# Vector-engine waits before the low half of the transposed low-rank activations in the mixer

A Trainium2 kernel in raw Bass, reviewed for correctness before it was run.

## The reference

~~~python
import math
import jax, jax.numpy as jnp
from jax import lax
import numpy as np
D_MODEL = 1024
BATCH = 1
SEQ = 256
DEPTH = 2
A_HEADS = 8
A_HEAD_DIM = 64
A_ROT_DIM = A_HEAD_DIM // 4
A_WIDTH = A_HEADS * A_HEAD_DIM
MOBA_BLOCK = 256
MOBA_TOPK = 3
MOBA_Q_CHUNK = 16
B_HEADS = 8
B_NOPE_DIM = 64
B_ROPE_DIM = 32
B_QK_DIM = B_NOPE_DIM + B_ROPE_DIM
B_V_DIM = 64
B_WIDTH = B_HEADS * B_V_DIM
B_Q_RANK = 384
B_KV_RANK = 256
ATTN_Q_BLOCK = 128
ROPE_THETA = 500000.0
N_BRANCH = 2
EPS = 1e-6
NEG = -1e30
D_FF = 2816
N_EXPERTS = 8
EXPERT_TOPK = 2
N_DENSE = (DEPTH + 1) // 2
N_MOE = DEPTH // 2
IN_SPLITS = (A_WIDTH, A_WIDTH, A_WIDTH, B_Q_RANK, B_KV_RANK, B_ROPE_DIM, N_BRANCH * D_MODEL)
IN_WIDTH = sum(IN_SPLITS)
SPLIT_IDX = tuple(int(v) for v in np.cumsum(IN_SPLITS)[:-1])
kernel_name = "hybrid_moba_mla_gated_moe_block"
def rms_norm(x, g):
    xf = x.astype(jnp.float32)
    y = xf * lax.rsqrt(jnp.mean(xf * xf, axis=-1, keepdims=True) + EPS)
    return (y * g.astype(jnp.float32)).astype(x.dtype)
def rope_tables(seq, rot_dim):
    inv = ROPE_THETA ** (-jnp.arange(0, rot_dim, 2, dtype=jnp.float32) / rot_dim)
    ang = jnp.arange(seq, dtype=jnp.float32)[:, None] * inv[None, :]
    return jnp.cos(ang), jnp.sin(ang)
def apply_rope(x, cos, sin):
    xf = x.astype(jnp.float32)
    x1, x2 = jnp.split(xf, 2, axis=-1)
    return jnp.concatenate([x1 * cos - x2 * sin, x2 * cos + x1 * sin], axis=-1).astype(x.dtype)
def rope_slice(x, start, rot_dim, cos, sin):
    return jnp.concatenate([x[..., :start],
                            apply_rope(x[..., start:start + rot_dim], cos, sin),
                            x[..., start + rot_dim:]], axis=-1)
def moba_attention(q, k, v):
    b, h, s, dh = q.shape
    nb = -(-s // MOBA_BLOCK)
    pad = nb * MOBA_BLOCK - s
    kp = jnp.pad(k, ((0, 0), (0, 0), (0, pad), (0, 0))).reshape(b, h, nb, MOBA_BLOCK, dh)
    vp = jnp.pad(v, ((0, 0), (0, 0), (0, pad), (0, 0))).reshape(b, h, nb, MOBA_BLOCK, dh)
    k_mean = jnp.mean(kp.astype(jnp.float32), axis=3)
    pos = jnp.arange(s)
    q_blk = pos // MOBA_BLOCK
    gate = jnp.einsum('bhsd,bhnd->bhsn', q.astype(jnp.float32), k_mean)
    past = jnp.arange(nb)[None, :] < q_blk[:, None]
    gate = jnp.where(past, gate, -jnp.inf)
    topk = min(MOBA_TOPK, nb)
    _, sel = lax.top_k(gate, topk)
    own = jnp.broadcast_to(q_blk.astype(sel.dtype), (b, h, s))[..., None]
    sel = jnp.concatenate([sel, own], axis=-1)
    n_slot = topk + 1
    r = jnp.arange(n_slot)
    slot_ok = (r[None, :] == topk) | (r[None, :] < q_blk[:, None])
    base = (jnp.arange(b)[:, None] * h + jnp.arange(h)[None, :]) * nb
    flat_idx = base[:, :, None, None].astype(sel.dtype) + sel
    k_flat = kp.reshape(b * h * nb, MOBA_BLOCK, dh)
    v_flat = vp.reshape(b * h * nb, MOBA_BLOCK, dh)
    nc = s // MOBA_Q_CHUNK
    c = MOBA_Q_CHUNK
    to_chunks = lambda t: t.reshape(b, h, nc, c, *t.shape[3:]).transpose(2, 0, 1, 3, *range(4, t.ndim + 1))
    q_c = to_chunks(q)
    fidx_c = to_chunks(flat_idx)
    sel_c = to_chunks(sel)
    ok_c = slot_ok.reshape(nc, c, n_slot)
    t_c = pos.reshape(nc, c)
    scale = 1.0 / math.sqrt(dh)
    p_off = jnp.arange(MOBA_BLOCK)
    def chunk_fn(args):
        qc, fidx, selc, okc, tc = args
        kg = jnp.take(k_flat, fidx, axis=0)
        vg = jnp.take(v_flat, fidx, axis=0)
        sc = jnp.einsum('bhcd,bhcrpd->bhcrp', qc, kg,
                        preferred_element_type=jnp.float32) * scale
        kpos = selc[..., None] * MOBA_BLOCK + p_off
        valid = okc[None, None, :, :, None] & (kpos <= tc[None, None, :, None, None])
        sc = jnp.where(valid, sc, NEG)
        pr = jax.nn.softmax(sc.reshape(b, h, c, -1), axis=-1).reshape(sc.shape)
        return jnp.einsum('bhcrp,bhcrpd->bhcd', pr.astype(vg.dtype), vg)
    out = lax.map(chunk_fn, (q_c, fidx_c, sel_c, ok_c, t_c))
    return out.transpose(1, 2, 0, 3, 4).reshape(b, h, s, dh)
def causal_attention(q, k, v):
    b, h, s, d = q.shape
    nq = s // ATTN_Q_BLOCK
    q_b = q.reshape(b, h, nq, ATTN_Q_BLOCK, d).transpose(2, 0, 1, 3, 4)
    kpos = jnp.arange(s)
    scale = 1.0 / math.sqrt(d)
    def blk(args):
        qc, i = args
        sc = jnp.einsum('bhqd,bhkd->bhqk', qc, k, preferred_element_type=jnp.float32) * scale
        qpos = i * ATTN_Q_BLOCK + jnp.arange(ATTN_Q_BLOCK)
        sc = jnp.where(kpos[None, :] <= qpos[:, None], sc, NEG)
        pr = jax.nn.softmax(sc, axis=-1)
        return jnp.einsum('bhqk,bhkd->bhqd', pr.astype(v.dtype), v)
    out = lax.map(blk, (q_b, jnp.arange(nq)))
    return out.transpose(1, 2, 0, 3, 4).reshape(b, h, s, -1)
def token_mixer(x, attn_norm, w_in, moba_qn, moba_kn, cq_norm, w_uq, ckv_norm, w_ukv,
                mla_qn, mla_kn, w_br_a, w_br_b, w_out):
    b, s, _ = x.shape
    hn = rms_norm(x, attn_norm)
    proj = hn @ w_in
    qa, ka, va, cq, ckv, kr, gates = jnp.split(proj, SPLIT_IDX, axis=-1)
    heads = lambda t, n: t.reshape(b, s, n, -1).transpose(0, 2, 1, 3)
    cos_a, sin_a = rope_tables(s, A_ROT_DIM)
    qa = rope_slice(rms_norm(heads(qa, A_HEADS), moba_qn), 0, A_ROT_DIM, cos_a, sin_a)
    ka = rope_slice(rms_norm(heads(ka, A_HEADS), moba_kn), 0, A_ROT_DIM, cos_a, sin_a)
    va = heads(va, A_HEADS)
    ya = moba_attention(qa, ka, va)
    ya = ya.transpose(0, 2, 1, 3).reshape(b, s, A_WIDTH)
    cos_b, sin_b = rope_tables(s, B_ROPE_DIM)
    qb = heads(rms_norm(cq, cq_norm) @ w_uq, B_HEADS)
    kv = heads(rms_norm(ckv, ckv_norm) @ w_ukv, B_HEADS)
    k_nope, vb = jnp.split(kv, [B_NOPE_DIM], axis=-1)
    k_rope = jnp.broadcast_to(kr[:, None], (b, B_HEADS, s, B_ROPE_DIM))
    kb = jnp.concatenate([k_nope, k_rope], axis=-1)
    qb = rope_slice(rms_norm(qb, mla_qn), B_NOPE_DIM, B_ROPE_DIM, cos_b, sin_b)
    kb = rope_slice(rms_norm(kb, mla_kn), B_NOPE_DIM, B_ROPE_DIM, cos_b, sin_b)
    yb = causal_attention(qb, kb, vb)
    yb = yb.transpose(0, 2, 1, 3).reshape(b, s, B_WIDTH)
    g_a, g_b = jnp.split(gates, 2, axis=-1)
    merged = jax.nn.sigmoid(g_a) * (ya @ w_br_a) + jax.nn.sigmoid(g_b) * (yb @ w_br_b)
    return merged @ w_out
def swiglu(h, w_gu, w_down):
    g, u = jnp.split(h @ w_gu, 2, axis=-1)
    return (jax.nn.silu(g) * u) @ w_down
def moe_swiglu(h, router_w, w_gu, w_down):
    logits = jnp.einsum('bsd,de->bse', h, router_w, preferred_element_type=jnp.float32)
    top_v, top_i = lax.top_k(logits, EXPERT_TOPK)
    probs = jax.nn.softmax(top_v, axis=-1)
    gate = jnp.einsum('bsk,bske->bse', probs,
                      jax.nn.one_hot(top_i, N_EXPERTS, dtype=jnp.float32))
    y = jnp.zeros_like(h)
    for e in range(N_EXPERTS):
        y = y + gate[..., e:e + 1].astype(h.dtype) * swiglu(h, w_gu[e], w_down[e])
    return y
def setup_inputs(seed: int = 0) -> dict:
    key = jax.random.key(seed)
    ks = jax.random.split(key, 24)
    f32 = jnp.float32
    def w(k, shape, fan_in):
        return jax.random.normal(k, shape, f32) * (fan_in ** -0.5)
    def g(k, shape):
        return 1.0 + 0.1 * jax.random.normal(k, shape, f32)
    return {
        "x": jax.random.normal(ks[0], (BATCH, SEQ, D_MODEL), f32),
        "attn_norm": g(ks[1], (DEPTH, D_MODEL)),
        "w_in": w(ks[2], (DEPTH, D_MODEL, IN_WIDTH), D_MODEL),
        "moba_q_norm": g(ks[3], (DEPTH, A_HEAD_DIM)),
        "moba_k_norm": g(ks[4], (DEPTH, A_HEAD_DIM)),
        "mla_cq_norm": g(ks[5], (DEPTH, B_Q_RANK)),
        "w_uq": w(ks[6], (DEPTH, B_Q_RANK, B_HEADS * B_QK_DIM), B_Q_RANK),
        "mla_ckv_norm": g(ks[7], (DEPTH, B_KV_RANK)),
        "w_ukv": w(ks[8], (DEPTH, B_KV_RANK, B_HEADS * (B_NOPE_DIM + B_V_DIM)), B_KV_RANK),
        "mla_q_norm": g(ks[9], (DEPTH, B_QK_DIM)),
        "mla_k_norm": g(ks[10], (DEPTH, B_QK_DIM)),
        "w_branch_a": w(ks[11], (DEPTH, A_WIDTH, D_MODEL), A_WIDTH),
        "w_branch_b": w(ks[12], (DEPTH, B_WIDTH, D_MODEL), B_WIDTH),
        "w_out": w(ks[13], (DEPTH, D_MODEL, D_MODEL), D_MODEL),
        "ffn_norm": g(ks[14], (DEPTH, D_MODEL)),
        "dense_w_gate_up": w(ks[15], (N_DENSE, D_MODEL, 2 * D_FF), D_MODEL),
        "dense_w_down": w(ks[16], (N_DENSE, D_FF, D_MODEL), D_FF),
        "router_w": w(ks[17], (N_MOE, D_MODEL, N_EXPERTS), D_MODEL),
        "expert_w_gate_up": w(ks[18], (N_MOE, N_EXPERTS, D_MODEL, 2 * D_FF), D_MODEL),
        "expert_w_down": w(ks[19], (N_MOE, N_EXPERTS, D_FF, D_MODEL), D_FF),
    }
def reference(x, attn_norm, w_in, moba_q_norm, moba_k_norm, mla_cq_norm, w_uq, mla_ckv_norm,
              w_ukv, mla_q_norm, mla_k_norm, w_branch_a, w_branch_b, w_out, ffn_norm,
              dense_w_gate_up, dense_w_down, router_w, expert_w_gate_up, expert_w_down):
    for l in range(DEPTH):
        x = x + token_mixer(x, attn_norm[l], w_in[l], moba_q_norm[l], moba_k_norm[l],
                            mla_cq_norm[l], w_uq[l], mla_ckv_norm[l], w_ukv[l],
                            mla_q_norm[l], mla_k_norm[l], w_branch_a[l], w_branch_b[l], w_out[l])
        h = rms_norm(x, ffn_norm[l])
        if l % 2 == 0:
            x = x + swiglu(h, dense_w_gate_up[l // 2], dense_w_down[l // 2])
        else:
            x = x + moe_swiglu(h, router_w[l // 2], expert_w_gate_up[l // 2], expert_w_down[l // 2])
    return x
_drawn_inputs = setup_inputs
def setup_inputs(seed=0):
    import zlib
    import numpy as np
    out = dict(_drawn_inputs(seed))
    spreads = {}
    factors = {}
    for name, (base, spread) in spreads.items():
        noise = np.random.default_rng([zlib.crc32(name.encode()), seed]).standard_normal(out[name].shape)
        drawn = base * np.exp(spread * noise) if base else spread * noise
        out[name] = __import__('jax').numpy.asarray(drawn.astype(out[name].dtype))
    for name, factor in factors.items():
        out[name] = (out[name] * factor).astype(out[name].dtype)
    return out
~~~

## The kernel before

This version failed with a data race:

~~~text
PsumBankConflict: PSUM bank conflict (core 0): DVE READ(ps4) and the earlier Activation READ(ps4) both use PSUM bank 4, partitions 0-31, and nothing orders them: the earlier instruction is Activation instruction #58 and engine DVE is only synchronized with Activation instructions through #57. Two engines may not access one 2048-byte PSUM bank within the same 32-partition quadrant at the same time, reads included and whether or not their bytes overlap (here partitions 0-127 on Activation and 0-127 on DVE): the bank is one single-ported RAM per partition and the hardware does not arbitrate. On trn2 the NEFF runs to completion and NRT reports TRAINIUM_NC_ERROR_TYPE_PSUM_COLLISION (NRT_EXEC_COMPLETED_WITH_ERR, code 1004), a colliding read can return corrupted data and a colliding Activation or DVE write is mostly dropped; measured for every pairing of a PE write, an Activation read or write and a DVE read or write in one block, clean across quadrants and across banks. Order the two with a semaphore wait, or put them on different banks. (neuron-cc's scheduler fences such pairs, in a pass concourse does not run; Tile serializes the accesses to each PSUM bank.)
Prior Instruction I-6736 : ACT Activation out=[dt.float32r@lowT_hi_49_set+256:[[1280, 128], [1, 256]]] in=[dt.float32@ps4_set+256:[[512, 128], [1, 256]], 0, dt.float32@gcol_set+33:[[42, 128], [1, 1]], 0] func=ActivationFunctionType.Identity  update:S[lowT_hi_set]++1
[cut]
~~~

Parts that the change does not touch are left out, as marked.

~~~python
import math
from contextlib import ExitStack
import numpy as np
import concourse.bass as bass
from concourse import mybir
F32 = mybir.dt.float32
F32R = mybir.dt.float32r
I32 = mybir.dt.int32
ALU = mybir.AluOpType
ACT = mybir.ActivationFunctionType
AX_X = mybir.AxisListType.X
P = 128
D = 1024
T = 256
NT = T // P
DT = D // P
DEPTH = 2
EPS = 1e-6
NEG = -1e30
THETA = 500000.0
HEADS = 8
A_DIM, A_ROT = 64, 16
B_NOPE, B_ROT, B_V = 64, 32, 64
B_DIM = B_NOPE + B_ROT
WIDTH = HEADS * A_DIM
Q_RANK, KV_RANK = 384, 256
LOW = Q_RANK + KV_RANK + B_ROT
OFF_Q, OFF_K, OFF_V, OFF_LOW = 0, WIDTH, 2 * WIDTH, 3 * WIDTH
OFF_GATE = OFF_LOW + LOW
DFF = 2816
NEXP, TOPK = 8, 2
CAP = 128
PASSES = -(-T // CAP)
ITEMS = NEXP * PASSES
FF_W = (512, 512, 512, 512, 384, 384)
FF_AT = (0, 512, 1024, 1536, 2048, 2432)
FF = len(FF_W)
BLOCKS = tuple(w // P for w in FF_W)
UNIT = 2048
SPLIT = 4
RAW = 3
E_RAW = 9
PER_ITEM = 6 * FF
# ... lines 44 to 59 left out
UNITS = mixer_units(0) + dense_units() + mixer_units(1)
U = {key[:3]: u for u, key in enumerate(UNITS)}
SIZE = [key[3] for key in UNITS]
NU = len(UNITS)
# ... lines 64 to 85 left out
CONST = {}
# ... lines 87 to 92 left out
NCONST = _at
# ... lines 94 to 130 left out
def trunk(nc, a, out, h_rows, acc):
# ... lines 132 to 192 left out
    LAST = {"low": lambda l, n: n == 3 and ("ckv", l, 1), "q": lambda l, n: n == 1 and ("q", l, 1),
# ... lines 194 to 202 left out
    with ExitStack() as ctx:
        def sb(name, shape, dt=F32):
            return ctx.enter_context(nc.sbuf_tensor(name, shape, dt))
        def sem(name):
            return ctx.enter_context(nc.semaphore(name))
# ... lines 208 to 212 left out
        ps = [ctx.enter_context(nc.psum_tensor(f"ps{b}", [P, 512], F32)) for b in range(8)]
# ... lines 214 to 221 left out
        MIX_COLS = 20224
# ... lines 223 to 331 left out
        low_scaled = sem("low_scaled")
        lowT_hi_set = sem("lowT_hi_set")
        kr_placed = sem("kr_placed")
        sq_ready = sem("sq_ready")
# ... lines 336 to 397 left out
        GN = {"attn": DT, "ffn": DT, "cq": 3, "ckv": 2}
        GL = 2 * DT + 5
# ... lines 400 to 402 left out
        NORM_GAIN = ((0, "attn"), (0, "ffn"), (1, "attn"))
        GAIN_ROW_DMAS = 4
# ... lines 405 to 493 left out
        def _(pe):
# ... lines 495 to 526 left out
            def mixer(l):
# ... lines 528 to 564 left out
                pe.wait_ge(low_scaled, 4 * (l + 1))
                for j, rs in enumerate(((0, 1), (2,), (3, 4))):
                    t_ = tile["lowT", l, j]
                    start(t_)
                    for n, r in enumerate(rs):
                        for t in range(NT):
                            last = pe.transpose(ps[t_.bank][:, (2 * n + t) * P:(2 * n + t + 1) * P],
# ... lines 572 to 944 left out
        def _(act):
# ... lines 946 to 983 left out
            def mixer(l):
# ... lines 985 to 992 left out
                for w, name in enumerate("qk"):
# ... lines 994 to 1001 left out
                    hi(u0 + 9 + 2 * w)
                for j, rs in enumerate(((0, 1), (2,), (3, 4))):
                    t_ = tile["lowT", l, j]
                    full(t_)
                    for n, r in enumerate(rs):
                        g = gain(l, "cq", r) if r < 3 else gain(l, "ckv", r - 3)
                        act.mul(lowT[0][:, r, :], ps[t_.bank][:, n * T:(n + 1) * T], g).then_inc(lowT_hi_set, 1)
                hi(u0 + 12)
                hi(u0 + 13)
# ... lines 1011 to 1130 left out
                copy_out(xT[:, 0:4, t * P:(t + 1) * P], t_, view(t_.bank, 4, P))
            def copy_high_e(i, p, first=False):
                n = unit_no(i, p)
                r, q, m = (p if first and p < 4 else p - 2) % E_RAW, split_of(p, first), unit_size(p)
                act.wait_ge(unit_in[r], loads_of(i, p))
                if isinstance(n, int) and n < SPLIT:
                    act.wait_ge(*unit_use(NU - SPLIT + n))
                else:
                    act.wait_ge(e_used, n + (1 - SPLIT))
                act.copy(w_hi[q][:, 0:m], e_raw[raw_of(p, first)][:, 0:m]).then_inc(e_hi_ready, 1)
            square(0, 0)
            square(0, 1)
            hi(0)
            at = 0
            for w, n in (("moba_q_norm", A_DIM), ("moba_k_norm", A_DIM), ("mla_q_norm", B_DIM), ("mla_k_norm", B_DIM)):
                act.dma_start(g_heads[:, :, at:at + n], a[w].partition_broadcast(P)).then_inc(heads_in, 16)
                at += n
            act.dma_start(router[:, :, :], a["router_w"][0].rearrange("(k p) e -> p k e", p=P)).then_inc(router_in, 16)
            act.wait_ge(gcol_set, 1)
            hT_high(0, 0)
            hi(1)
            hi(2)
            hT_high(0, 1)
            hi(3)
            mixer(0)
            square(1, 0)
            hi(29)
            hi(30)
            hT_high(1, 0)
            hi(31)
            hi(32)
            square(1, 1)
            hT_high(1, 1)
            dense()
            square(2, 0)
            hi(67)
            hT_high(2, 0)
            square(2, 1)
            hi(68)
            hT_high(2, 1)
            mixer(1)
            square(3, 0)
            copy_high_e(0, 0, True)
            copy_high_e(0, 1, True)
            turned_x(0)
            copy_high_e(0, 2, True)
            turned_x(1)
            square(3, 1)
            for t in range(NT):
                act.wait_ge(h_gained, t + 1)
                act.dma_start(h_rows[t * P:(t + 1) * P, :], h[:, t, :]).then_inc(h_out, 16)
            act.dma_start(acc[0:T, :].rearrange("(t p) c -> p t c", p=P), x[:, :, :]).then_inc(acc_in, 16)
            act.dma_start(acc[T:T + CAP, :], x[:, 0, :]).then_inc(acc_in, 16)
            act.wait_ge(route_ready, 1)
            act.activation(r16[4], r16[1], ACT.Exp).then_inc(route_exp, 1)
            copy_high_e(0, 3, True)
            def gathered(i):
                for g in range(2):
                    act.wait_ge(gath_done, i * 2 + (g + 1))
                    act.copy(eT[0][:, 4 * g:4 * g + 4, :], view(6 + g, 4, CAP)).then_inc(gath_hi, 1)
            def silu_e(i, j, first):
                act.wait_ge(e_used, unit_no(i, up_at(j) + 1) + 1)
                if not (first and j == 0):
                    act.wait_ge(hid_done, i * FF + j)
                act.activation(e_act[:, 0:FF_W[j]], ps[0][:, 0:FF_W[j]], ACT.Silu).then_inc(e_silu, 1)
            def turned_high_e(no, blocks):
                act.wait_ge(turn_done, no)
                act.copy(e_hidT[0][:, 0:blocks, :], view(2, blocks, CAP)).then_inc(e_turned_hi, 1)
            def results(now, used):
                act.wait_ge(meta_now, now)
                for half in range(2):
                    act.wait_ge(e_used, used[half])
                    act.mul(y_rows[:, half * 512:(half + 1) * 512], ps[4 + half][:, :], gate_now).then_inc(y_out, 1)
            def item(i, first=False):
                order = [p for p in range(PER_ITEM) if not (first and p in (4, 5))]
                silus = {(7 if first and j == 0 else up_at(j) + 5): j for j in range(FF)}
                turns = {(9 if first and j == 0 else up_at(j) + 9): j for j in range(FF - 1)}
                for p in order:
                    if p in silus:
                        silu_e(i, silus[p], first)
                    if not (first and p < SPLIT):
                        copy_high_e(i, p, first)
                    if p == 0:
                        if not first:
                            act.wait_ge(e_used, i * PER_ITEM - 4)
                        gathered(i)
                    if p == 3 and not first:
                        turned_high_e(i * FF, BLOCKS[-1])
                    if p == 9 and not first:
                        results(i, [unit_no(i, 5) + 1] * 2)
                    if p in turns:
                        turned_high_e(i * FF + (turns[p] + 1), BLOCKS[turns[p]])
            def finish_items(i):
                for piece in range(2):
                    r, q, m = (piece - 2) % E_RAW, split_of(piece, False), unit_size(4 + piece)
                    act.wait_ge(unit_in[r], i * (16 * PER_ITEM // E_RAW) + 16 * PER_ITEM // E_RAW)
                    act.wait_ge(e_used, i * PER_ITEM + (PER_ITEM + piece - 1 - SPLIT))
                    act.copy(w_hi[q][:, 0:m], e_raw[raw_of(piece, False)][:, 0:m]).then_inc(e_hi_ready, 1)
                turned_high_e(i * FF + FF, BLOCKS[-1])
                results(i + 1, [i * PER_ITEM + (PER_ITEM - 1), i * PER_ITEM + PER_ITEM])
            item(0, True)
            with act.Fori(1, NEXP) as i:
                item(i)
            act.wait_ge(items_known, 1)
            last = act.value_load(last_item[0:1, 0:1], min_val=NEXP - 1, max_val=ITEMS - 1)
            with act.If(last > NEXP - 1):
                with act.Fori(NEXP, ITEMS) as i:
                    item(i)
            finish_items(last)
        @block.vector
        def _(dve):
            steps = [0]
            def step(ins):
                steps[0] += 1
                ins.then_inc(dve_step, 1)
                dve.wait_ge(dve_step, steps[0])
            def full(t_):
                dve.wait_ge(filled[t_.bank], t_.fill)
            def lo(u):
                q, m = u % SPLIT, SIZE[u]
                dve.wait_ge(hi_ready, u + 1)
                dve.tensor_tensor(w_lo[q][:, 0:m], raw[u % RAW][:, 0:m], w_hi[q][:, 0:m].bitcast(F32),
                                  ALU.subtract).then_inc(split, 1)
            def normed(n, t):
                dve.wait_ge(norm_rstd, 2 * n + t + 1)
                dve.tensor_scalar(h[:, t, :], x[:, t, :], rs_x[:, t:t + 1], None, ALU.mult).then_inc(h_scaled, 1)
            def hT_low(n, t):
                for g in range(2):
                    t_ = tile["hT", n, t, g]
                    dve.wait_ge(hT_hi_set, 16 * n + 8 * t + 4 * g + 4)
                    for m in range(4):
                        kt = 4 * g + m
                        cols = slice(t * P, (t + 1) * P)
                        dve.scalar_tensor_tensor(
                            out=hT_lo[:, kt, cols], in0=ps[t_.bank][:, m * P:(m + 1) * P], scalar=gain(*NORM_GAIN[n], kt),
                            in1=hT_hi[:, kt, cols].bitcast(F32), op0=ALU.mult, op1=ALU.subtract).then_inc(drained[t_.bank], 1)
            def head_pieces(l, w):
                branch_b = w >= 2
                buf = (qk_b if branch_b else qk_a)[:, w % 2, :, :]
                dim, rot = (B_DIM, B_ROT) if branch_b else (A_DIM, A_ROT)
                lo_ = B_NOPE if branch_b else 0
                name = "b" if branch_b else "a"
                heads = buf.rearrange("p t (h c) -> p (t h) c", c=dim)
                g0 = (0, A_DIM, 2 * A_DIM, 2 * A_DIM + B_DIM)[w]
                g = g_heads[:, l, g0:g0 + dim].unsqueeze(1).broadcast_to([P, NT * HEADS, dim])
                rs = rs_h[:, w, :].unsqueeze(2).broadcast_to([P, NT * HEADS, dim])
                by_head = buf.rearrange("p t (h c) -> p t h c", c=dim)
                half = rot // 2
                table = lambda s: con(f"{s}_{name}").rearrange("p (t r) -> p t r", t=NT)
                cos = table("cos").unsqueeze(2).broadcast_to([P, NT, HEADS, rot])
                sin = table("sin").unsqueeze(2).broadcast_to([P, NT, HEADS, rot])
                tmp = rot_tmp[:, 0:NT * HEADS * rot].rearrange("p (t h r) -> p t h r", t=NT, h=HEADS)
                x12 = by_head[:, :, :, lo_:lo_ + rot]
                def scale():
                    dve.wait_ge(head_rstd, 4 * l + w + 1)
                    step(dve.tensor_tensor(heads, heads, rs, ALU.mult))
                def gains():
                    step(dve.tensor_tensor(heads, heads, g, ALU.mult))
                def cross():
                    dve.tensor_tensor(tmp[:, :, :, 0:half], x12[:, :, :, half:], sin[:, :, :, 0:half], ALU.mult)
                    step(dve.tensor_tensor(tmp[:, :, :, half:], x12[:, :, :, 0:half], sin[:, :, :, half:], ALU.mult))
                def straight():
                    step(dve.tensor_tensor(x12, x12, cos, ALU.mult))
                def total():
                    step(dve.tensor_tensor(x12, x12, tmp, ALU.add))
                    dve.sem_inc(qk_normed, 1)
                return [scale, gains, cross, straight, total]
            def mixer(l):
                u0 = U["low", l, 0]
                lo(u0 + 4)
                lo(u0 + 5)
                lo(u0 + 6)
                lo(u0 + 7)
                dve.wait_ge(low_rstd, l + 1)
                for t in range(NT):
                    for j, (lo_, hi) in enumerate(((0, Q_RANK), (Q_RANK, Q_RANK + KV_RANK))):
                        t_ = tile[("cq", "ckv")[j], l, t]
                        dve.wait_ge(drained[t_.bank], t_.done)
                        dve.tensor_scalar(low[:, t, lo_:hi], low[:, t, lo_:hi], rs_low[:, 2 * t + j:2 * t + j + 1], None,
                                          ALU.mult).then_inc(low_scaled, 1)
                def sum_squares(w):
                    dve.wait_ge(sq_ready, 4 * l + w + 1)
                    dim = B_DIM if w >= 2 else A_DIM
                    dve.reduce_sum(ss_h[:, w, :], sq[w % 2][:, 0:NT * HEADS * dim].rearrange("p (h c) -> p h c", c=dim),
                                   AX_X).then_inc(sq_used, 1)
                def heads_a(w):
                    for t in range(NT):
                        t_ = tile["qk"[w], l, t]
                        dve.wait_ge(drained[t_.bank], t_.done)
                    for piece in head_pieces(l, w):
                        piece()
                lo(u0 + 8)
                sum_squares(0)
                lo(u0 + 9)
                heads_a(0)
                lo(u0 + 10)
                sum_squares(1)
                lo(u0 + 11)
                for j, rs in enumerate(((0, 1), (2,), (3, 4))):
                    t_ = tile["lowT", l, j]
                    for n, r in enumerate(rs):
                        dve.wait_ge(lowT_hi_set, 5 * l + r + 1)
                        g = gain(l, "cq", r) if r < 3 else gain(l, "ckv", r - 3)
                        dve.scalar_tensor_tensor(out=lowT[1][:, r, :], in0=ps[t_.bank][:, n * T:(n + 1) * T], scalar=g,
                                                 in1=lowT[0][:, r, :].bitcast(F32), op0=ALU.mult, op1=ALU.subtract).then_inc(
                            drained[t_.bank], 1)
                lo(u0 + 12)
                heads_a(1)
                lo(u0 + 13)
                sum_squares(2)
                lo(u0 + 14)
                lo(u0 + 15)
                lo(u0 + 16)
                sum_squares(3)
                for t in range(NT):
                    for half in range(2):
                        t_ = tile["uq", l, t, half]
                        dve.wait_ge(drained[t_.bank], t_.done)
                def softmax_max(k):
                    t_ = tile["s", l, k]
                    full(t_)
                    if k >= 2:
                        dve.wait_ge(exp_done, 16 * l + k - 1)
                    scale = (A_DIM if k < HEADS else B_DIM) ** -0.5
                    ins = dve.scalar_tensor_tensor(out=sc[:, k % 2, :], in0=ps[t_.bank][:, 0:3 * P], scalar=scale,
                                                   in1=con("mask"), op0=ALU.mult, op1=ALU.add)
                    ins.then_inc(drained[t_.bank], 1)
                    dve.wait_ge(drained[t_.bank], t_.done)
                    dve.reduce_max(row_max[:, k % 2, 0:1], sc[:, k % 2, 0:P], AX_X)
                    step(dve.reduce_max(row_max[:, k % 2, 1:2], sc[:, k % 2, P:3 * P], AX_X))
                    dve.tensor_scalar(neg_max[:, k % 2, :], row_max[:, k % 2, :], -1.0, None, ALU.mult).then_inc(max_ready, 1)
                def take_y(quad):
                    b, q = quad // 2, quad % 2
                    dve.wait_ge(exp_done, 16 * l + 4 * quad + 4)
                    inv = row_inv[:, b, :, 4 * q:4 * q + 4]
                    step(dve.reciprocal(inv, row_sum[:, b, :, 4 * q:4 * q + 4]))
                    t_ = tile["y", l, quad]
                    full(t_)
                    dve.tensor_tensor(y[:, b, :, q * T:(q + 1) * T].rearrange("p t (h c) -> p t h c", c=A_DIM),
                                      ps[t_.bank][:, :].rearrange("p (t h c) -> p t h c", t=NT, c=A_DIM),
                                      inv.unsqueeze(3).broadcast_to([P, NT, 4, A_DIM]), ALU.mult).then_inc(drained[t_.bank], 1)
                def yT_low(b):
                    for j in range(2):
                        t_ = tile["yT", l, b, j]
                        dve.wait_ge(yT_hi_set, 4 * l + 2 * b + j + 1)
                        ms = slice(4 * b + 2 * j, 4 * b + 2 * j + 2)
                        dve.tensor_tensor(yT[1][:, ms, :], view(t_.bank, 2, T), yT[0][:, ms, :].bitcast(F32),
                                          ALU.subtract).then_inc(drained[t_.bank], 1)
                pieces_b = head_pieces(l, 2) + head_pieces(l, 3)
                for k in range(16):
                    softmax_max(k)
                    for piece in pieces_b[2 * k:2 * k + 2]:
                        piece()
                    if k >= 2 and k % 2 == 0:
                        lo(u0 + 16 + k // 2)
                    if k >= 5 and (k - 5) % 4 == 0:
                        take_y((k - 5) // 4)
                    if k == 12:
                        yT_low(0)
                lo(u0 + 24)
                take_y(3)
                yT_low(1)
                def merged_low(m):
                    dve.wait_ge(merged_hi_set, DT * l + m + 1)
                    dve.tensor_tensor(merged[1][:, m, :], prod[:, m % 2, 0:T], merged[0][:, m, :].bitcast(F32),
                                      ALU.subtract).then_inc(merged_ready, 1)
                for m in range(DT):
                    t_ = tile["br", l, m]
                    full(t_)
                    dve.wait_ge(gate_ready, 4 * l + m // 2 + 1)
                    pair = prod[:, m % 2, :].rearrange("p (b c) -> p b c", b=2)
                    gates = gate.rearrange("p (b m) c -> p m b c", b=2)[:, m, :, :]
                    ins = dve.tensor_tensor(pair, view(t_.bank, 2, T), gates, ALU.mult)
                    ins.then_inc(drained[t_.bank], 1)
                    dve.wait_ge(drained[t_.bank], t_.done)
                    dve.tensor_tensor(pair[:, 0, :], pair[:, 0, :], pair[:, 1, :], ALU.add).then_inc(merged_sum, 1)
                    if m:
                        merged_low(m - 1)
                    if m in (4, 5):
                        lo(u0 + 21 + m)
                merged_low(DT - 1)
                lo(u0 + 27)
                lo(u0 + 28)
            def add_to_x(t, *key):
                for half in range(2):
                    t_ = tile[(*key, t, half)]
                    if key[0] == "dense":
                        dve.wait_ge(d_y, 2 * t + half + 1)
                    else:
                        full(t_)
                    xs = x[:, t, half * 512:(half + 1) * 512]
                    dve.tensor_tensor(xs, xs, ps[t_.bank][:, :], ALU.add).then_inc(drained[t_.bank], 1)
            def dense():
                def hidden(j, t):
                    dve.wait_ge(d_silu, 2 * j + t + 1)
                    dve.wait_ge(*unit_use(U["gu", j, 3]))
                    w = FF_W[j]
                    dve.tensor_tensor(d_hid[:, t, 0:w], d_act[:, t, 0:w], ps[2 + t][:, 0:w], ALU.mult).then_inc(d_hid_done, 1)
                def turned_low(j):
                    for t in range(NT):
                        dve.wait_ge(d_turned_hi, 2 * j + t + 1)
                        cols = slice(t * P, (t + 1) * P)
                        parts = [part_[:, 0:BLOCKS[j], cols] for part_ in d_hidT[j % 2]]
                        dve.tensor_tensor(parts[1], view((4 if j == 0 else 2) + t, BLOCKS[j], P), parts[0].bitcast(F32),
                                          ALU.subtract).then_inc(d_turned, 1)
                for u in range(U["gu", 0, 0], U["dn", FF - 1, 0]):
                    kind, j, p, _ = UNITS[u]
                    if kind == "gu" and p == 3:
                        for t in range(NT):
                            hidden(j, t)
                    if kind == "gu" and p == 1 and j == 1:
                        turned_low(0)
                    lo(u + SPLIT)
                    if kind == "dn" and p == 0:
                        turned_low(j + 1)
            def turned_x(t):
                t_ = tile["xT", t, 1]
                full(t_)
                dve.tensor_copy(xT[:, 4:8, t * P:(t + 1) * P], view(t_.bank, 4, P)).then_inc(drained[t_.bank], 1)
            def gained(t):
                dve.wait_ge(norm_rstd, 6 + t + 1)
                dve.scalar_tensor_tensor(out=h[:, t, :], in0=x[:, t, :], scalar=rs_x[:, t:t + 1], in1=g_row, op0=ALU.mult,
                                         op1=ALU.mult).then_inc(h_gained, 1)
            def low_of_unit(no, raw_, q, m):
                dve.wait_ge(e_hi_ready, no)
                dve.tensor_tensor(w_lo[q][:, 0:m], e_raw[raw_][:, 0:m], w_hi[q][:, 0:m].bitcast(F32),
                                  ALU.subtract).then_inc(e_split, 1)
            def split_low_e(i, p, first=False):
                low_of_unit(unit_no(i, p) + 1, raw_of(p, first), split_of(p, first), unit_size(p))
            dve.wait_ge(const_in, 16)
            dve.wait_ge(gcol_turned, 1)
            dve.tensor_copy(gcol[:, :], ps[7][:, 0:2 * GL]).then_inc(gcol_set, 1)
            normed(0, 0)
            lo(0)
            dve.wait_ge(gcol_set, 1)
            hT_low(0, 0)
            normed(0, 1)
            lo(1)
            lo(2)
            hT_low(0, 1)
            lo(3)
            dve.wait_ge(heads_in, 16 * 4)
            dve.wait_ge(router_in, 16)
            ffn = gcol[:, DEPTH * G0["ffn"] + DT:DEPTH * G0["ffn"] + 2 * DT]
            dve.tensor_tensor(router[:, :, :], router[:, :, :], ffn.unsqueeze(2).broadcast_to([P, DT, NEXP]),
                              ALU.mult).then_inc(router_set, 1)
            mixer(0)
            add_to_x(0, "wo", 0)
            normed(1, 0)
            lo(29)
            lo(30)
            hT_low(1, 0)
            add_to_x(1, "wo", 0)
            lo(31)
            normed(1, 1)
            lo(32)
            hT_low(1, 1)
            dense()
            add_to_x(0, "dense")
            normed(2, 0)
            lo(67)
            add_to_x(1, "dense")
            hT_low(2, 0)
            normed(2, 1)
            lo(68)
            hT_low(2, 1)
            mixer(1)
            add_to_x(0, "wo", 1)
            split_low_e(0, 0, True)
            split_low_e(0, 1, True)
            turned_x(0)
            dve.wait_ge(g_row_in, 16)
            gained(0)
            add_to_x(1, "wo", 1)
            turned_x(1)
            gained(1)
            dve.memset(route[:, 0:2, ITEMS + 1:ITEMS + 2], -1.0)
            dve.memset(route[:, 2:6, ITEMS + 1:ITEMS + 2], 0.0)
            for t in range(NT):
                dve.tensor_copy(route[:, 2 + 2 * t, 0:ITEMS + 1], con("token")[:, t:t + 1].broadcast_to([P, ITEMS + 1]))
            t_ = tile["route"]
            full(t_)
            lg, less, tmp16, chosen, ex = r16[0], r16[1], r16[2], r16[3], r16[4]
            dve.tensor_tensor(lg, view(t_.bank, NT, NEXP), rs_x.unsqueeze(2).broadcast_to([P, NT, NEXP]),
                              ALU.mult).then_inc(drained[t_.bank], 1)
            dve.wait_ge(drained[t_.bank], t_.done)
            other = lg.unsqueeze(2).broadcast_to([P, NT, NEXP, NEXP])
            own = lg.unsqueeze(3).broadcast_to([P, NT, NEXP, NEXP])
            lower = con("lower8").rearrange("p (e j) -> p e j", e=NEXP).unsqueeze(1).broadcast_to([P, NT, NEXP, NEXP])
            dve.tensor_tensor(r128[0], other, own, ALU.is_gt)
            step(dve.tensor_tensor(r128[1], other, own, ALU.is_equal))
            step(dve.tensor_tensor(r128[1], r128[1], lower, ALU.mult))
            step(dve.tensor_tensor(r128[0], r128[0], r128[1], ALU.add))
            step(dve.reduce_sum(tmp16, r128[0], AX_X))
            dve.tensor_scalar(chosen, tmp16, TOPK - 0.5, None, ALU.is_lt).then_inc(sel_bits, 1)
            step(dve.reduce_max(r2[0], lg, AX_X))
            dve.tensor_tensor(less, lg, r2[0].unsqueeze(2).broadcast_to([P, NT, NEXP]), ALU.subtract).then_inc(route_ready, 1)
            dve.wait_ge(sel_bits, 1)
            dve.wait_ge(route_exp, 1)
            step(dve.tensor_tensor(ex, ex, chosen, ALU.mult))
            step(dve.reduce_sum(r2[1], ex, AX_X))
            step(dve.reciprocal(r2[2], r2[1]))
# ... lines 1533 to 1692 left out
_INS = ["x", "attn_norm", "w_in", "moba_q_norm", "moba_k_norm", "mla_cq_norm", "w_uq", "mla_ckv_norm", "w_ukv",
        "mla_q_norm", "mla_k_norm", "w_branch_a", "w_branch_b", "w_out", "ffn_norm", "dense_w_gate_up",
        "dense_w_down", "router_w", "expert_w_gate_up", "expert_w_down"]
def build(nc, shapes):
    args = {n: nc.dram_tensor(f"in_{n}_dram", s, F32, kind="ExternalInput").ap() for n, s in shapes.items()}
    out = nc.dram_tensor("out_dram", (1, T, D), F32, kind="ExternalOutput").ap()
    h_rows = nc.dram_tensor("h_rows_dram", (T, D), F32, kind="Internal").ap()
    acc = nc.dram_tensor("acc_rows_dram", (T + CAP, D), F32, kind="Internal").ap()
# ... lines 1701 to 1711 left out
~~~

## The change

The transposed and gained cq/ckv activations are split into a rounded high part, written by the scalar engine, and a residual, written by the vector engine. Both parts are read from the same PSUM tile, which may hold two 256-column pieces. The change makes the vector engine wait once per tile, until the scalar engine has produced the high part of every piece in it. The two engines then never read one bank at the same time, while they can still overlap across different tiles.

~~~diff
--- before.py
+++ after.py
@@ -1327,10 +1327,10 @@
                 sum_squares(1)
                 lo(u0 + 11)
                 for j, rs in enumerate(((0, 1), (2,), (3, 4))):
                     t_ = tile["lowT", l, j]
+                    dve.wait_ge(lowT_hi_set, 5 * l + rs[-1] + 1)
                     for n, r in enumerate(rs):
-                        dve.wait_ge(lowT_hi_set, 5 * l + r + 1)
                         g = gain(l, "cq", r) if r < 3 else gain(l, "ckv", r - 3)
                         dve.scalar_tensor_tensor(out=lowT[1][:, r, :], in0=ps[t_.bank][:, n * T:(n + 1) * T], scalar=g,
                                                  in1=lowT[0][:, r, :].bitcast(F32), op0=ALU.mult, op1=ALU.subtract).then_inc(
                             drained[t_.bank], 1)
~~~

## The check

The check is the build for the chip, then a run in the instruction-level simulator with its race detector on. The run must end, and the outputs must be finite and agree with the reference within bounds. The ways it can end:

A. it passes
B. a data race: two accesses to the same memory (SBUF, PSUM or DRAM) that nothing orders, a PSUM bank conflict among them
C. a semaphore race: a wait that different increments can meet, or an increment or clear that is not ordered with a wait and can change what the wait sees
D. deadlock or hang: instructions wait on each other for ever, whether the build finds the cycle, the simulator stops, or the run times out
E. NaN or inf turns up in an output or on the way
F. wrong values: finite, but they differ from the reference by more than the check allows
G. a read of memory that was never written or still holds another tile's data, or an access out of bounds
H. the build refuses the kernel: no space, an operand or instruction that the hardware rules do not allow, or a check of the builder such as low-precision accumulation
I. the chip stops the program with an error

## The review, before the run

**The changed place.** The tiles are `((0, 1), (2,), (3, 4))`. ACT runs `act.mul(lowT[0][:, r, :], ps[t_.bank][:, n * T:(n + 1) * T], g).then_inc(lowT_hi_set, 1)` for r = 0..4 in order, which is five increments per layer.

DVE used to wait for `5 * l + r + 1`. At r = 0 it could therefore read the bank while ACT read columns 256..511 for r = 1. That is the reported pair, `ps4_set+256` with gain column 33.

DVE now waits for `5 * l + rs[-1] + 1`. For l = 0 that is 2, 3, 5 and for l = 1 it is 7, 8, 10. Each value equals the count after ACT's last read of that tile. The increments are attached to the reading activations themselves, so they fire on completion. The Trainium skill's PSUM page states the rule this must meet: different engines' accesses to one bank and quadrant need ordering, reads included.

**The single wait still covers the SBUF reads.** `in1=lowT[0][:, r, :]` needs the high part of r. The new value is at least the old one for every r in the tile, so no read of `lowT[0]` has lost its order.

**Neighbouring tiles.** ACT may start tile j+1 while DVE reads tile j. If the banks differ there is no conflict. If they were the same, PE's `start(t_)` should wait for the earlier tile's `drained`, and ACT's `full(t_)` comes after PE's fill. The body of `start` is not shown.

**Counts.** `drained[t_.bank]` still gets one increment per r, that is 2, 1, 2, all from DVE. `t_.done` therefore needs no change. `lowT_hi_set` has a single producer, so no other increment can meet the wait.

**Deadlock.** Between the two `act.mul` of a tile, ACT waits for nothing. It needs only `full(t_)` at the tile's start, which PE raises after all the tile's transposes. PE needs `low_scaled` at `4 * (l + 1)`, and DVE issues those four increments earlier. DVE's `lo(u0 + 11)` needs `hi(u0 + 11)`, which ACT issues at `hi(u0 + 9 + 2 * w)` with w = 1, before the lowT loop. ACT's `hi(u0 + 12)` comes after its lowT loop and DVE's `lo(u0 + 12)` after its own. The later wait adds no cycle.

**Other banks read by both ACT and DVE.**
- `hT_low` waits for `16 * n + 8 * t + 4 * g + 4`, the end of the whole four-piece bank. It is safe.
- `yT_low` waits per tile j. ACT's side is not shown; one read per tile would match the count of 4 per layer.
- Dense `turned_low` waits for `2 * j + t + 1` per bank.
- `turned_x` gives DVE tile (t, 1). ACT's tile is not visible but appears to be the other half.
- `softmax_max`, `take_y`, the branch products and `add_to_x` read PSUM from DVE; ACT's side there is mostly not shown.
- Expert `gathered` and `turned_high_e` make one ACT read per bank, each with its own count. The DVE side is not shown.

**Buffer reuse.** `sc` and `neg_max` at k % 2 wait for `exp_done` at `16 * l + k - 1`, the exp of k − 2. `prod[:, m % 2]` is overwritten at m + 2, after `merged_low(m)` has waited for ACT's copy at m + 1.

**Numerics and shapes.** Arithmetic, slices and gains are untouched. The residual is `ps * g - hi` with the same gain column as the high part. The gain index is consistent: cq starts at column 32, so r = 1 in layer 0 is column 33, as in the trace.

**Least trusted.** The earlier run stopped in the first mixer, so this report does not show the later phases clean. The cut expert code, with its register-valued waits, cannot be closed from the text. A second bank conflict or ordering fault there is the main remaining risk.

Chances: A 0.73, B 0.11, C 0.03, D 0.04, E 0.01, F 0.04, G 0.02, H 0.01, I 0.01.

Forecast: A

## The result

The version failed with a data race.

~~~text
RaceCondition: Single-core race (core 0)
WRITE(mix) without proper synchronization with prior op READ(mix) which is DVE instruction #163, but this WRITE is only synchronized with DVE instructions through #161.
Prior Instruction I-8588 : DVE TensorTensor wait:S[merged_hi_set]>=1 out=[dt.float32r@merged_lo_54_set:[[2048, 128], [1, 256]]] in=[dt.float32@mix_set+14080:[[20224, 128], [1, 256]], dt.float32@merged_hi_53_set:[[2048, 128], [1, 256]]] op=AluOpType.subtract  update:S[merged_ready]++1
Current Instruction I-8591 : DVE TensorTensor wait:S[gate_ready]>=2 out=[dt.float32@mix_set+14080:[[20224, 128], [1, 512]]] in=[dt.float32@ps6_set:[[512, 128], [1, 512]], dt.float32@mix_set+3328:[[20224, 128], [2048, 2], [1, 256]]] op=AluOpType.mult  update:S[bank6_drained]++1
~~~

## The repair

A later version passed the same check. Against the failing version:

~~~diff
--- before.py
+++ after.py
@@ -1392,18 +1392,20 @@
                 yT_low(1)
                 def merged_low(m):
                     dve.wait_ge(merged_hi_set, DT * l + m + 1)
                     dve.tensor_tensor(merged[1][:, m, :], prod[:, m % 2, 0:T], merged[0][:, m, :].bitcast(F32),
                                       ALU.subtract).then_inc(merged_ready, 1)
                 for m in range(DT):
                     t_ = tile["br", l, m]
                     full(t_)
                     dve.wait_ge(gate_ready, 4 * l + m // 2 + 1)
+                    if m > 1:
+                        dve.wait_ge(merged_ready, DT * l + m - 1)
                     pair = prod[:, m % 2, :].rearrange("p (b c) -> p b c", b=2)
                     gates = gate.rearrange("p (b m) c -> p m b c", b=2)[:, m, :, :]
                     ins = dve.tensor_tensor(pair, view(t_.bank, 2, T), gates, ALU.mult)
                     ins.then_inc(drained[t_.bank], 1)
                     dve.wait_ge(drained[t_.bank], t_.done)
                     dve.tensor_tensor(pair[:, 0, :], pair[:, 0, :], pair[:, 1, :], ALU.add).then_inc(merged_sum, 1)
                     if m:
                         merged_low(m - 1)
                     if m in (4, 5):
~~~

## Why

**The fault.** The race is in the branch-merge loop of the DVE `mixer`. That code is the same before and after the change.

Trip m writes slot m % 2 of `prod`: `ins = dve.tensor_tensor(pair, view(t_.bank, 2, T), gates, ALU.mult)`. It waits for that multiply with `dve.wait_ge(drained[t_.bank], t_.done)`, adds into `pair[:, 0, :]`, and then issues `merged_low(m - 1)`. That subtraction reads `prod[:, m % 2, 0:T]` for the previous m and ends in `.then_inc(merged_ready, 1)`. DVE does not wait for `merged_ready` before trip m + 1 writes the same slot.

**Counting it out.** The prior instruction waits for `merged_hi_set` ≥ 1. Since the wait is `DT * l + m + 1`, this is `merged_low(0)` of layer 0, issued in trip 1.

The current instruction waits for `gate_ready` ≥ 2. From `4 * l + m // 2 + 1`, that is trip 2 or 3 of layer 0. It writes at `mix_set+14080`, the address `merged_low(0)` reads, so it uses slot 0 and is trip 2.

Trip 1 issues three DVE instructions: the multiply, the add and the subtraction. The subtraction is #163, so the multiply is #161 and the add #162. The last DVE completion that DVE waited for is trip 1's multiply, which matches "only synchronized with DVE instructions through #161". The write of trip 2 overlaps the read of #163, and nothing orders the two.

The waits ahead of trip 2's multiply, `full(t_)` and `gate_ready`, did not cover #163 either. The tool's count shows this.

**The reviewed change.** The new `dve.wait_ge(lowT_hi_set, 5 * l + rs[-1] + 1)` plays no part in this race. This run went past the lowT phase of layer 0 without the earlier bank conflict. The passing version keeps the line, which clears layer 1 as well. The earlier version stopped before the merge loop, so the race was hidden.

**The repair.** Its two lines are `if m > 1:` and `dve.wait_ge(merged_ready, DT * l + m - 1)`. At trip m the slot was last read by `merged_low(m - 2)`. That is subtraction m − 1 of the layer, after DT from each earlier layer, so the required count is exactly `DT * l + m - 1`. At trip 2 of layer 0 it is 1; at trip 2 of layer 1 it is 9.

In the code shown only `merged_low` increments `merged_ready`, eight times per layer. The awaited subtraction always stands earlier in DVE's own stream, so no cycle arises. The wait makes a real completion order, so it cures the race and does not merely silence the report.

Trips 0 and 1 need no such wait in layer 0. In layer 1 their slots were last read as `prod` by `merged_low(6)` and `merged_low(7)` of layer 0. Many DVE waits on later instructions lie between, among them the `step` calls, and the passing run agrees.

## On a chip

Nothing shown proves harm for this order of accesses. The Trainium skill's VectorE page reports measured stale reads when a Vector instruction reads what the one before it wrote with no semaphore between, but it measures no later write overtaking an earlier instruction's read, which is the case here. Whether trip 2's write could reach bytes that the subtraction had not yet read is therefore open.

## The review in hindsight

The review looked at the right buffer and closed it with the wrong event: "`prod[:, m % 2]` is overwritten at m + 2, after `merged_low(m)` has waited for ACT's copy at m + 1." That wait on `merged_hi_set` stands before the subtraction. It covers ACT's work on the slot, while the subtraction's own read of `prod` comes after it. Program order on DVE was taken for completion without a check.

The visible code pointed at the gap, though the PE and ACT code behind `full(t_)` and `gate_ready` is left out. `merged_low` ends in `.then_inc(merged_ready, 1)`, and no `dve.wait_ge(merged_ready, ...)` exists in the DVE code printed. The kernel orders DVE against itself elsewhere: `step` increments `dve_step` and waits for it, and the multiply in this loop is followed by a wait on `drained`. Listing every reader of slot 0 before trip 2, with the wait that proves each one finished, would have left the subtraction without a visible wait.

The lowT analysis was right, and so was the warning that the earlier report does not show later phases clean. The review placed the main remaining risk in the left-out expert code, and B got only 0.11.

## What to carry to other kernels

When a double-buffered slot is written again, list every reader of the old contents, readers on the same engine included, and name the wait that proves each finished. A wait placed before a reader says nothing about that reader's completion, and in this run the race detector did not accept issue order on DVE as order. When a fix removes an early failure, treat all code behind the old stopping point as unchecked, even if the diff does not touch it.
